# A change to a kernel

A Trainium2 kernel in Tile. Each change is traced through the code before it is run; then its result is given, and at the end why.

## The inputs

From the reference program:

~~~python
D_MODEL = 2048
BATCH = 1
SEQ = 256
DEPTH = 1
HEAD_DIM = 128
N_HEADS_A = 8
N_HEADS_B = 8
D_A = N_HEADS_A * HEAD_DIM
D_B = N_HEADS_B * HEAD_DIM
D_MIX = D_A + D_B
IDX_HEADS = 16
IDX_DIM = 64
DSA_TOPK_MAX = 256
MOBA_BLOCK = 256
MOBA_TOPK_MAX = 3
DSA_Q_CHUNK = 64
MOBA_Q_CHUNK = 16
RMS_EPS = 1e-6
NEG_INF = -1e30
COL_WIDTHS = [D_A, D_A, D_A, D_A,
              IDX_HEADS * IDX_DIM, IDX_DIM, IDX_HEADS,
              D_B, D_B, D_B, D_B]
D_IN = sum(COL_WIDTHS)
COL_SPLITS = [int(s) for s in np.cumsum(COL_WIDTHS)[:-1]]
kernel_name = "hybrid_dsa_moba_adaln_block"
_drawn_inputs = setup_inputs
def setup_inputs(seed: int = 0) -> dict:
    key = jax.random.key(seed)
    ks = jax.random.split(key, 12)
    nrm = jax.random.normal
    x = nrm(ks[0], (BATCH, SEQ, D_MODEL), jnp.float32)
    c = nrm(ks[1], (BATCH, D_MODEL), jnp.float32)
    w_ada = nrm(ks[2], (DEPTH, D_MODEL, 3 * D_MODEL), jnp.float32) * (0.5 * D_MODEL ** -0.5)
    b_ada = 0.01 * nrm(ks[3], (DEPTH, 3 * D_MODEL), jnp.float32)
    g_norm = 1.0 + 0.02 * nrm(ks[4], (DEPTH, D_MODEL), jnp.float32)
    w_in = nrm(ks[5], (DEPTH, D_MODEL, D_IN), jnp.float32) * D_MODEL ** -0.5
    q_norm_a = 1.0 + 0.02 * nrm(ks[6], (DEPTH, HEAD_DIM), jnp.float32)
    k_norm_a = 1.0 + 0.02 * nrm(ks[7], (DEPTH, HEAD_DIM), jnp.float32)
    k_norm_idx = 1.0 + 0.02 * nrm(ks[8], (DEPTH, IDX_DIM), jnp.float32)
    q_norm_b = 1.0 + 0.02 * nrm(ks[9], (DEPTH, HEAD_DIM), jnp.float32)
    k_norm_b = 1.0 + 0.02 * nrm(ks[10], (DEPTH, HEAD_DIM), jnp.float32)
    w_out = nrm(ks[11], (DEPTH, D_MIX, D_MODEL), jnp.float32) * D_MIX ** -0.5
    return {"x": x, "c": c, "w_ada": w_ada, "b_ada": b_ada, "g_norm": g_norm, "w_in": w_in,
            "q_norm_a": q_norm_a, "k_norm_a": k_norm_a, "k_norm_idx": k_norm_idx,
            "q_norm_b": q_norm_b, "k_norm_b": k_norm_b, "w_out": w_out}
def setup_inputs(seed=0):
    import zlib
    import numpy as np
    out = dict(_drawn_inputs(seed))
    spreads = {}
    factors = {'b_ada': 7.178,
     'g_norm': 5.366,
     'q_norm_a': 8.0,
     'k_norm_a': 8.0,
     'k_norm_idx': 7.349,
     'q_norm_b': 8.0,
     'k_norm_b': 8.0}
    for name, (base, spread) in spreads.items():
        noise = np.random.default_rng([zlib.crc32(name.encode()), seed]).standard_normal(out[name].shape)
        drawn = base * np.exp(spread * noise) if base else spread * noise
        out[name] = __import__('jax').numpy.asarray(drawn.astype(out[name].dtype))
    for name, factor in factors.items():
        out[name] = (out[name] * factor).astype(out[name].dtype)
    return out
~~~

## The kernel

This version passes the check below.

~~~python
from contextlib import ExitStack, contextmanager
import concourse.bass as bass
import concourse.tile as tile
from concourse import mybir
from concourse.masks import make_identity
from concourse._compat import with_exitstack
F32 = mybir.dt.float32
F32R = mybir.dt.float32r
AF = mybir.ActivationFunctionType
ALU = mybir.AluOpType
P = 128
L = 256
D = 2048
KT = D // P
DIN = 9296
HD = 128
EPS = 1e-6
BIG = 2.56e32
NEG = -1e30
DONE = -3e38
TOPK = 64
COLS = {
    "i0": (4096, 384), "i1": (4480, 384), "i2": (4864, 336),
    "qa0": (0, 512), "qa1": (512, 512), "ka0": (1024, 512), "ka1": (1536, 512),
    "va0": (2048, 512), "va1": (2560, 512), "za0": (3072, 512), "za1": (3584, 512),
    "qb0": (5200, 512), "qb1": (5712, 512), "kb0": (6224, 512), "kb1": (6736, 512),
    "vb0": (7248, 512), "vb1": (7760, 512), "zb0": (8272, 512), "zb1": (8784, 512),
}
QUADS = ["b0", "b1", "a0", "a1"]
FINAL = ["i2", "i0", "i1"] + [c + q for q in QUADS for c in "zqkv"]
ORDER = ([c + q for q in QUADS[1:] for c in "zqkv"] + ["i2", "i0", "i1"] + [c + QUADS[0] for c in "zqkv"])
EDGES = [0, 1] + list(range(2, KT + 1, 2))
CHUNKS = list(zip(EDGES, EDGES[1:]))
NC = len(CHUNKS)
ADA_AT, ADA_FIRST, ADA_GAP, ADA_LAG, GATE_AT, GATE_GAP = 4, 4, 5.5, 2, 150, 8
NO_WAIT = mybir.DependencyInfo(mybir.DependencyClass.NoSync, mybir.DependencyReason.DATA)
@with_exitstack
def hybrid_block(ctx: ExitStack, tc: tile.TileContext, x, cols, w_ada_t, w_in, w_out, out):
    nc = tc.nc
    consts = ctx.enter_context(tc.tile_pool(name="consts", bufs=1))
    hp = ctx.enter_context(tc.tile_pool(name="hp", bufs=27))
    up = ctx.enter_context(tc.tile_pool(name="up", bufs=37))
    rawp = ctx.enter_context(tc.tile_pool(name="rawp", bufs=4))
    wsp = ctx.enter_context(tc.tile_pool(name="wsp", bufs=4))
    work = ctx.enter_context(tc.tile_pool(name="work", bufs=2))
    psum = ctx.enter_context(tc.tile_pool(name="psum", bufs=1, space=bass.MemoryType.PSUM))
    def u_tile(name, dt=F32, shape=(P, 512)):
        return up.tile(list(shape), dt, tag="u", name=name)
    def h_tile(name, dt=F32):
        return hp.tile([P, L], dt, tag="h", name=name)
    def mm_tile(name):
        return psum.tile([P, 512], F32, tag="mm", bufs=4, name=name)
    def ps_tile(tag, name):
        return psum.tile([P, 512], F32, tag=tag, bufs=1, name=name)
    last_on = {}
    @contextmanager
    def in_order():
        traced = nc.cur_bb.bb.instructions
        n = len(traced)
        yield
        for ins in traced[n:]:
            if ins.engine in last_on:
                tc.add_manual_dep(ins, last_on[ins.engine].name, NO_WAIT, reason="in_order")
            last_on[ins.engine] = ins
    cc = consts.tile([P, 85], F32, name="cc")
    nc.sync.dma_start(cc, cols)
    ident = consts.tile([P, P], F32, name="ident")
    make_identity(nc, ident)
    mhalf = consts.tile([P, 8], F32, name="mhalf")
    nc.vector.memset(mhalf, -0.5)
    dist_i = work.tile([P, 384], mybir.dt.int32, name="dist_i", tag="at", bufs=4)
    nc.gpsimd.iota(dist_i[:, :P], pattern=[[-1, P]], base=0, channel_multiplier=1)
    nc.gpsimd.iota(dist_i[:, P:], pattern=[[-1, L]], base=P, channel_multiplier=1)
    dist = consts.tile([P, 384], F32, name="dist")
    nc.vector.tensor_copy(dist, dist_i)
    sc = consts.tile([P, 384], F32, name="sc")
    nc.gpsimd.memset(sc, 0.0)
    for lo, n, b in ((0, P, 0), (P, L, P)):
        for tl, fill in ((dist, BIG), (sc, NEG)):
            nc.gpsimd.affine_select(out=tl[:, lo:lo + n], in_=tl[:, lo:lo + n], pattern=[[-1, n]],
                                    compare_op=ALU.is_ge, fill=fill, base=b, channel_multiplier=1)
    dista = consts.tile([P, 384], F32, name="dista")
    c_col, bmod, gcol, bgate = cc[:, 0:16], cc[:, 16:48], cc[:, 48:64], cc[:, 69:85]
    kidx_col = cc[:, 68:69]
    s_col = consts.tile([P, 16], F32, name="s_col")
    tnh = consts.tile([P, 16], F32, name="tnh")
    nc.scalar.activation(tnh, c_col, AF.Tanh, scale=0.5)
    nc.vector.scalar_tensor_tensor(s_col, tnh, 1.0, c_col, op0=ALU.add, op1=ALU.mult)
    nc.vector.tensor_scalar(s_col, s_col, 0.5, None, op0=ALU.mult)
    s_row = consts.tile([P, D], F32, name="s_row")
    for n in range(4):
        pt = mm_tile(f"pts{n}")
        for k in range(4):
            nc.tensor.transpose(pt[:, k * P:(k + 1) * P], s_col[:, 4 * n + k:4 * n + k + 1].to_broadcast([P, P]),
                                ident)
        with in_order():
            nc.vector.tensor_copy(s_row[:, n * 512:(n + 1) * 512], pt)
    for k0, k1 in CHUNKS:
        one = bmod[:, k0 + k1:2 * k1]
        nc.gpsimd.tensor_scalar(one, one, 1.0, None, op0=ALU.add)
    gneg = {}
    for i, g in enumerate("ab"):
        gt = consts.tile([P, 1], F32, name=f"gneg{g}")
        nc.vector.scalar_tensor_tensor(gt, cc[:, 64 + 2 * i:65 + 2 * i], -(HD ** -0.5),
                                       cc[:, 65 + 2 * i:66 + 2 * i], op0=ALU.mult, op1=ALU.mult)
        gneg[g] = gt
    def rsqrt(dst, ssq, n):
        nc.gpsimd.tensor_scalar(dst, ssq, 1.0 / n, EPS, op0=ALU.mult, op1=ALU.add)
        nc.gpsimd.tensor_tensor(dst, dst, mhalf[:, :dst.shape[1]], op=ALU.pow)
    w_in_r = w_in.rearrange("(k p) n -> p k n", p=P)
    w_out_r = w_out.rearrange("(k p) n -> p k n", p=P)
    loads = []
    def ada_loads(c):
        ls = [dict(kind="ada", c=c, col=s * KT + k, to=("mod", c, s * (k1 - k0) + k - k0), h=(0, D))
              for k0, k1 in [CHUNKS[c]] for k in range(k0, k1) for s in range(2)]
        ls[-1]["end"] = c
        return ls
    def w_load(src, g, c0, w, kts, kset, first, last, start, final):
        return dict(kind="w", src=src, g=g, c0=c0, w=w, kts=kts, kset=kset, first=first, last=last,
                    start=start, final=final)
    loads += ada_loads(0)
    half = dict(loads[-1])
    loads[-1]["h"], half["h"], half["to"] = (0, D // 2), (D // 2, D), ("mod", 0, "half")
    del loads[-1]["end"]
    loads.append(half)
    ada = [ld for c in range(1, NC) for ld in ada_loads(c)]
    gates = [dict(kind="ada", col=2 * KT + j, to=("gate", j // 4, j % 4), h=(0, D)) for j in range(KT)]
    for n in range(4):
        gates[4 * n + 3]["end"] = NC + n
    known, ready = CHUNKS[0][1], []
    pos = {g: 0 for g in ORDER}
    n_kt, ada_at, gate_at = 0, ADA_AT, GATE_AT
    def between():
        nonlocal ada_at, gate_at
        if ada and n_kt >= ada_at:
            for _ in range(ADA_FIRST if ada_at == ADA_AT else 1):
                ld = ada.pop(0)
                loads.append(ld)
                if "end" in ld:
                    ready.append((n_kt + ADA_LAG, CHUNKS[ld["end"]][1]))
            ada_at += ADA_GAP
        elif gates and n_kt >= gate_at:
            loads.append(gates.pop(0))
            gate_at += GATE_GAP
    turn = list(ORDER)
    while turn:
        while ready and (ready[0][0] <= n_kt or known == pos[turn[0]]):
            known = ready.pop(0)[1]
            if known == KT:
                turn.sort(key=FINAL.index)
        g = turn.pop(0)
        c0, w = COLS[g]
        seg0, end = pos[g], known
        assert end > seg0
        gs = [c + g[1:] for c in "zqkv"]
        if g[0] == "z" and end == seg0 + 1 and [pos[o] for o in gs] == 4 * [seg0]:
            between()
            turn = [o for o in turn if o not in gs]
            members = [w_load(w_in_r, o, COLS[o][0], 512, [seg0], "h", True, True, seg0 == 0, end == KT)
                       for o in gs]
            loads.append(dict(kind="quad", quad=g[1:], k=seg0, members=members))
            n_kt += 4
            for o in gs:
                pos[o] = end
                if end < KT:
                    turn.append(o)
            continue
        for k in range(seg0, end, 4):
            n = min(4, end - k)
            between()
            loads.append(w_load(w_in_r, g, c0, w, list(range(k, k + n)), "h", k == seg0, k + n == end,
                                seg0 == 0, end == KT))
            n_kt += n * w / 512
        pos[g] = end
        if end < KT:
            turn.append(g)
    loads += gates
    yk = {"b0": range(8, 12), "b1": range(12, 16), "a0": range(0, 4), "a1": range(4, 8)}
    seq = [(0, QUADS[:3]), (1, QUADS[:3]), (0, QUADS[3:]), (1, QUADS[3:]), (2, QUADS), (3, QUADS)]
    for n, qs in seq:
        for q in qs:
            loads.append(w_load(w_out_r, f"o{n}", n * 512, 512, list(yk[q]), "y", q == QUADS[0],
                                q == QUADS[-1], True, True))
    n_start = 2 * CHUNKS[0][1] + 1
    loads.insert(n_start - 1, loads.pop(n_start))
    n_issued = 0
    late = []
    def issue(upto):
        nonlocal n_issued
        while n_issued < min(upto, len(loads)):
            ld = loads[n_issued]
            raw = rawp.tile([P, 2048], F32, tag="raw", name=f"raw{n_issued}")
            if ld["kind"] == "ada":
                h0, h1 = ld["h"]
                ld["v"] = raw[:, :h1 - h0]
                nc.sync.dma_start(ld["v"], w_ada_t[ld["col"] * P:(ld["col"] + 1) * P, h0:h1])
                while late:
                    nc.sync.dma_start(*late.pop(0))
            elif ld["kind"] == "quad":
                q, k = ld["quad"], ld["k"]
                base, off = 0 if q[0] == "a" else COLS["qb0"][0], 512 * int(q[1])
                v = raw.rearrange("p (c n) -> p c n", n=512)
                src = w_in[k * P:(k + 1) * P, base:base + 4096].rearrange("p (c n) -> p c n", n=1024)
                first_c = (COLS[ld["members"][0]["g"]][0] - base - off) // 1024
                if n_issued == n_start - 1:
                    nc.sync.dma_start(v[:, first_c:first_c + 1, :], src[:, first_c:first_c + 1, off:off + 512])
                    rest = [(lo, hi) for lo, hi in ((first_c + 1, 4), (0, first_c)) if hi > lo]
                    late.extend((v[:, lo:hi, :], src[:, lo:hi, off:off + 512]) for lo, hi in rest)
                else:
                    nc.sync.dma_start(v, src[:, :, off:off + 512])
                for m in ld["members"]:
                    c = (COLS[m["g"]][0] - base - off) // 1024
                    m["v"] = v[:, c:c + 1, :]
            else:
                kts, w = ld["kts"], ld["w"]
                v = raw[:, :len(kts) * w].rearrange("p (k n) -> p k n", n=w)
                nc.sync.dma_start(v, ld["src"][:, kts[0]:kts[-1] + 1, ld["c0"]:ld["c0"] + w])
                ld["v"] = v
            n_issued += 1
    mod = {}
    def gemv(ld):
        kind, c, i = ld["to"]
        if (kind, c) not in mod:
            mod[kind, c] = work.tile([P, 8], F32, name=f"m{kind}{c}", tag="m" + kind)
        i = 7 if i == "half" else i
        h0, h1 = ld["h"]
        nc.vector.tensor_tensor_reduce(out=ld["v"], in0=ld["v"], in1=s_row[:, h0:h1], scale=1.0, scalar=0.0,
                                       op0=ALU.mult, op1=ALU.add, accum_out=mod[kind, c][:, i:i + 1])
        if "end" in ld:
            ada_done.append(ld["end"])
    ada_done = []
    subs = []
    for li, ld in enumerate(loads):
        for m in ld.get("members", [ld] if ld["kind"] == "w" else []):
            n = len(m["kts"])
            parts = [(o, min(o + 2, n)) for o in range(0, n, 2)]
            for o, e in parts:
                subs.append(dict(li=li, ld=m, o=o, e=e, first=m["first"] and o == 0, last=m["last"] and e == n))
    next_load = 0
    def cast_hi(j):
        nonlocal next_load
        if j >= len(subs):
            return
        sb = subs[j]
        while next_load <= sb["li"]:
            issue(next_load + 4)
            if loads[next_load]["kind"] == "ada":
                gemv_todo.append(loads[next_load])
            next_load += 1
        flush_gemv()
        ld = sb["ld"]
        v = ld["v"][:, sb["o"]:sb["e"], :]
        n, w = v.shape[1], v.shape[2]
        hi = wsp.tile([P, 2, 512], F32R, tag="wh", name=f"wh{j}")
        nc.scalar.activation(hi[:, :n, :w], v, AF.Copy)
        sb["hi"] = hi
    def cast_lo(j):
        if j >= len(subs):
            return
        sb = subs[j]
        v = sb["ld"]["v"][:, sb["o"]:sb["e"], :]
        n, w = v.shape[1], v.shape[2]
        lo = wsp.tile([P, 2, 512], F32R, tag="wl", name=f"wl{j}")
        nc.vector.tensor_tensor(lo[:, :n, :w], v, sb["hi"][:, :n, :w].bitcast(F32), op=ALU.subtract)
        sb["lo"] = lo
    gemv_todo = []
    def flush_gemv():
        while gemv_todo:
            gemv(gemv_todo.pop(0))
    issue(1)
    xt = []
    for t in range(2):
        for j in range(4):
            xx = u_tile(f"x_{t}_{j}")
            nc.sync.dma_start(xx, x[t * P:(t + 1) * P, j * 512:(j + 1) * 512])
            xt.append(xx)
    ssx = consts.tile([P, 8], F32, name="ssx")
    rx = consts.tile([P, 2], F32, name="rx")
    def x_norm(t):
        for j in range(4):
            junk = work.tile([P, 512], F32, name=f"junkx{t}{j}", tag="big", bufs=2)
            with in_order():
                nc.scalar.activation(junk, xt[4 * t + j], AF.Square, accum_out=ssx[:, 4 * t + j:4 * t + j + 1])
        r = rx[:, t:t + 1]
        with in_order():
            nc.vector.tensor_reduce(r, ssx[:, 4 * t:4 * t + 4], axis=mybir.AxisListType.X, op=ALU.add)
            rsqrt(r, r, D)
    def x_scale(j):
        for t in range(2):
            if j == 0 and t == 1:
                nc.gpsimd.tensor_scalar(xt[4 * t + j], xt[4 * t + j], rx[:, t:t + 1], 0.0, op0=ALU.mult, op1=ALU.add)
            else:
                nc.scalar.activation(xt[4 * t + j], xt[4 * t + j], AF.Copy, scale=rx[:, t:t + 1])
    xnT, ptx = {}, {}
    def x_transpose(k2):
        pt = ptx[k2] = ps_tile(("tr", "s", "pt", "pv")[k2 % 4], f"ptx{k2}")
        for t in range(2):
            for i in range(2):
                k = 2 * k2 + i
                nc.tensor.transpose(pt[:, i * L + t * P:i * L + (t + 1) * P],
                                    xt[4 * t + k // 4][:, (k % 4) * P:(k % 4 + 1) * P], ident)
    def x_gain(k):
        xnT[k] = h_tile(f"xnT{k}")
        nc.scalar.activation(xnT[k], ptx[k // 2][:, k % 2 * L:(k % 2 + 1) * L], AF.Copy, scale=gcol[:, k:k + 1])
    hhi, hlo = {}, {}
    def start_mod():
        m = 2 * CHUNKS[0][1] - 1
        ss = mod["mod", 0]
        nc.vector.tensor_tensor(ss[:, :m], ss[:, :m], bmod[:, :m], op=ALU.add)
    def build_h(b):
        k0, k1 = CHUNKS[b]
        n = k1 - k0
        ss = mod["mod", b]
        if b == 0:
            m = 2 * n - 1
            nc.vector.scalar_tensor_tensor(ss[:, m:m + 1], ss[:, 7:8], ss[:, m:m + 1], bmod[:, m:m + 1],
                                           op0=ALU.add, op1=ALU.add)
        else:
            nc.vector.tensor_tensor(ss[:, :2 * n], ss[:, :2 * n], bmod[:, 2 * k0:2 * k1], op=ALU.add)
        for i in range(n):
            k = k0 + i
            sh, am = ss[:, i:i + 1], ss[:, n + i:n + i + 1]
            hhi[k] = h_tile(f"hhi{k}", F32R)
            if b == 0:
                nc.scalar.activation(hhi[k], xnT[k], AF.Identity, bias=sh, scale=am)
                nc.vector.tensor_scalar(xnT[k], xnT[k], am, sh, op0=ALU.mult, op1=ALU.add)
            else:
                nc.scalar.activation(xnT[k], xnT[k], AF.Identity, bias=sh, scale=am)
                nc.scalar.activation(hhi[k], xnT[k], AF.Copy)
            hlo[k] = h_tile(f"hlo{k}", F32R)
            nc.vector.tensor_tensor(hlo[k], xnT[k], hhi[k].bitcast(F32), op=ALU.subtract)
        yield 0
    gate_bc = {}
    def build_gate(n):
        gz = mod["gate", n]
        nc.vector.tensor_tensor(gz[:, :4], gz[:, :4], bgate[:, 4 * n:4 * n + 4], op=ALU.add)
        pm = ps_tile("pv", f"pgate{n}")
        for k in range(4):
            nc.tensor.transpose(pm[:, k * P:(k + 1) * P], gz[:, k:k + 1].to_broadcast([P, P]), ident)
        gate_bc[n] = u_tile(f"gate{n}")
        nc.scalar.activation(gate_bc[n], pm, AF.Copy)
        yield 0
    proj = {}
    quad = {}
    yT = {}
    kiT = consts.tile([P, L], F32, name="kiT")
    w2 = consts.tile([P, 32], F32, name="w2")
    sm = consts.tile([P, 64], F32, name="sm")
    def idx_k():
        for t in range(2):
            src = proj["i2", t]
            junk = work.tile([P, P], F32, name=f"junki{t}", tag="junk")
            nc.scalar.activation(junk[:, :64], src[:, 256:320], AF.Square, accum_out=sm[:, t:t + 1])
            nc.vector.tensor_scalar(w2[:, 16 * t:16 * t + 16], src[:, 320:336], 2.0 ** -5, None, op0=ALU.mult)
        rsqrt(sm[:, 2:4], sm[:, 0:2], 64)
        yield 0
        kk = work.tile([P, 384], F32, name="kk", tag="at", bufs=4)
        for t in range(2):
            for j in range(2):
                nc.scalar.activation(kk[:, t * P + j * 64:t * P + j * 64 + 64], proj["i2", t][:, 256:320],
                                     AF.Copy, scale=sm[:, 2 + t:3 + t])
        yield 0
        pt = ps_tile("pt", "ptk")
        for t in range(2):
            nc.tensor.transpose(pt[:, t * P:(t + 1) * P], kk[:, t * P:(t + 1) * P], ident)
        nc.scalar.activation(kiT, pt[:, :L], AF.Copy, scale=kidx_col)
        yield 0
    def idx_pair(p):
        yield ("need", [f"i{p // 3}"])
        g, c = f"i{p // 3}", (p % 3) * P
        pt = ps_tile("tr", f"ptq{p}")
        for t in range(2):
            nc.tensor.transpose(pt[:, t * P:(t + 1) * P], proj[g, t][:, c:c + P], ident)
        qi = work.tile([P, L], F32, name=f"qi{p}", tag="qi")
        nc.scalar.activation(qi, pt[:, :L], AF.Copy)
        yield 0
        for j in range(2):
            h = 2 * p + j
            ps = ps_tile("s" if j == 0 else "pv", f"lg{h}")
            r0 = 64 * j
            nc.tensor.matmul(ps[:, :P], qi[r0:r0 + 64, :P], kiT[r0:r0 + 64, :P], start=True, stop=True)
            nc.tensor.matmul(ps[:, P:384], qi[r0:r0 + 64, P:], kiT[r0:r0 + 64, :], start=True, stop=True)
            rl = work.tile([P, 384], F32, name=f"rl{h}", tag="at", bufs=4)
            nc.scalar.activation(rl, ps[:, :384], AF.Relu)
            for t, lo, hi in ((0, 0, P), (1, P, 384)):
                nc.vector.scalar_tensor_tensor(sc[:, lo:hi], rl[:, lo:hi], w2[:, 16 * t + h:16 * t + h + 1],
                                               sc[:, lo:hi], op0=ALU.mult, op1=ALU.add)
        yield 0
    def idx_top():
        m8 = work.tile([P, 16], F32, name="m8", tag="m8")
        for r in range(TOPK // 8):
            for t, lo, hi in ((0, 0, P), (1, P, 384)):
                nc.vector.max(m8[:, 8 * t:8 * t + 8], sc[:, lo:hi])
            for t, lo, hi in ((0, 0, P), (1, P, 384)):
                nc.vector.match_replace(out=sc[:, lo:hi], in_to_replace=m8[:, 8 * t:8 * t + 8],
                                        in_values=sc[:, lo:hi], imm_value=DONE)
            yield 0
        nc.vector.tensor_scalar(dista, sc, DONE * 0.5, BIG, op0=ALU.is_ge, op1=ALU.mult)
        nc.vector.tensor_tensor(dista, dista, dist, op=ALU.add)
        yield 0
    def chain(*gs):
        for g in gs:
            yield from g
    def prep(q, c):
        ssq = quad.setdefault((q, c), work.tile([P, 16], F32, name=f"ss{c}{q}", tag="ss", bufs=3))
        for t in range(2):
            for h in range(4):
                junk = work.tile([P, P], F32, name=f"j{c}{q}{t}{h}", tag="junk")
                nc.scalar.activation(junk, proj[c + q, t][:, h * HD:(h + 1) * HD], AF.Square,
                                     accum_out=ssq[:, 4 * t + h:4 * t + h + 1])
        rsqrt(ssq[:, 8:16], ssq[:, 0:8], HD)
        yield 1
        for t in range(2):
            for h in range(4):
                s = proj[c + q, t][:, h * HD:(h + 1) * HD]
                nc.scalar.activation(s, s, AF.Copy, scale=ssq[:, 8 + 4 * t + h:9 + 4 * t + h])
        yield 0
    def prep_z(q):
        for t in range(2):
            z = proj["z" + q, t]
            th = work.tile([P, 512], F32, name=f"th{q}{t}", tag="big", bufs=2)
            nc.scalar.activation(th, z, AF.Tanh, scale=0.5)
            nc.vector.scalar_tensor_tensor(z, th, 1.0, z, op0=ALU.add, op1=ALU.mult)
            yield 0
    def head(q, h):
        hs = slice(h * HD, (h + 1) * HD)
        hid = int(q[1]) * 4 + h
        name = f"{q}{h}"
        pt = ps_tile("tr", "tr" + name)
        for i, c in enumerate("qk"):
            for t in range(2):
                nc.tensor.transpose(pt[:, i * L + t * P:i * L + (t + 1) * P], proj[c + q, t][:, hs], ident)
        qk = work.tile([P, 512], F32, name="qk" + name, tag="qk", bufs=2)
        nc.vector.tensor_copy(qk[:, :L], pt[:, :L])
        nc.scalar.activation(qk[:, L:], pt[:, L:], AF.Copy, scale=gneg[q[0]])
        nb = work.tile([P, 384], F32, name="nb" + name, tag="nb", bufs=2)
        nc.gpsimd.tensor_scalar(nb, dista if q[0] == "a" else dist, 2.0 ** -(hid + 1), 0.0,
                                op0=ALU.mult, op1=ALU.add)
        yield 1
        ps = ps_tile("s", "s" + name)
        nc.tensor.matmul(ps[:, :P], qk[:, :P], qk[:, L:L + P], start=True, stop=True)
        nc.tensor.matmul(ps[:, P:384], qk[:, P:L], qk[:, L:], start=True, stop=True)
        ns = work.tile([P, 384], F32, name="ns" + name, tag="at", bufs=4)
        st = work.tile([P, 8], F32, name="st" + name, tag="st", bufs=4)
        for t, lo, hi in ((0, 0, P), (1, P, 384)):
            nc.vector.tensor_tensor_reduce(out=ns[:, lo:hi], in0=ps[:, lo:hi], in1=nb[:, lo:hi], scale=1.0,
                                           scalar=3e38, op0=ALU.add, op1=ALU.min, accum_out=st[:, t:t + 1])
        for t, lo, hi in ((0, 0, P), (1, P, 384)):
            nc.scalar.activation(ns[:, lo:hi], ns[:, lo:hi], AF.Exp, bias=st[:, t:t + 1], scale=-1.0,
                                 accum_out=st[:, 2 + t:3 + t])
        yield 1
        yield ("need", ["prepz" + q, "v" + q])
        pp = ps_tile("pt", "pt" + name)
        for i in range(3):
            nc.tensor.transpose(pp[:, i * P:(i + 1) * P], ns[:, i * P:(i + 1) * P], ident)
        pT = work.tile([P, 384], F32, name="pT" + name, tag="pT", bufs=2)
        nc.scalar.activation(pT, pp[:, :384], AF.Copy)
        nc.vector.reciprocal(st[:, 4:6], st[:, 2:4])
        for t in range(2):
            z = proj["z" + q, t][:, hs]
            nc.vector.tensor_scalar(z, z, st[:, 4 + t:5 + t], None, op0=ALU.mult)
        yield 1
        pv = ps_tile("pv", "pv" + name)
        nc.tensor.matmul(pv[:, :L], proj["v" + q, 0][:, hs], pT[:, :L], start=True, stop=False,
                         skip_group_check=True)
        nc.tensor.matmul(pv[:, P:L], proj["v" + q, 1][:, hs], pT[:, L:], start=False, stop=True,
                         skip_group_check=True)
        for t in range(2):
            nc.tensor.transpose(pv[:, L + t * P:L + (t + 1) * P], proj["z" + q, t][:, hs], ident)
        yg = work.tile([P, 512], F32, name="yg" + name, tag="yg", bufs=1)
        nc.scalar.activation(yg[:, :L], pv[:, L:], AF.Copy, scale=0.5)
        nc.vector.tensor_tensor(yg[:, L:], pv[:, :L], yg[:, :L], op=ALU.mult)
        k = (0 if q[0] == "a" else 8) + hid
        y = u_tile(f"yT{k}", F32R, (P, 2, L))
        nc.scalar.activation(y[:, 0, :], yg[:, L:], AF.Copy)
        nc.vector.tensor_tensor(y[:, 1, :], yg[:, L:], y[:, 0, :].bitcast(F32), op=ALU.subtract)
        yT[k] = y
        yield 0
    class Bg:
        def __init__(self):
            self.tasks = []
            self.done = set()
            self.now = 0
        def add(self, gen, mark=None, after=()):
            self.tasks.append(dict(gen=gen, mark=mark, at=self.now, need=set(after)))
        def step(self, budget):
            self.now += 1
            for t in list(self.tasks):
                if budget <= 0:
                    break
                if t["at"] > self.now or not t["need"] <= self.done:
                    continue
                if self.advance(t):
                    budget -= 1
        def advance(self, t):
            try:
                r = next(t["gen"])
            except StopIteration:
                self.tasks.remove(t)
                if t["mark"]:
                    self.done.add(t["mark"])
                return False
            if isinstance(r, tuple):
                t["need"] = set(r[1])
                if t["need"] <= self.done:
                    return self.advance(t)
                return True
            t["at"] = self.now + 1 + r
            return True
        def drain(self, mark):
            while mark not in self.done:
                n = len(self.done)
                before = self.now
                self.now += 1
                for t in list(self.tasks):
                    if t["need"] <= self.done:
                        self.advance(t)
                        if mark in self.done:
                            break
                assert self.now - before < 1000
    bg_q = Bg()
    LA = 2
    def start_gemv(i):
        nonlocal next_load
        issue(i + 4)
        with in_order():
            gemv(loads[i])
        next_load = i + 1
    for i in range(n_start - 1):
        start_gemv(i)
        if i == 0:
            x_norm(0)
            x_norm(1)
            with in_order():
                x_scale(0)
                x_transpose(0)
    issue(n_start + 4)
    next_load = n_start
    with in_order():
        cast_hi(0)
        cast_lo(0)
        x_gain(0)
        start_mod()
        x_scale(1)
        for k in range(1, CHUNKS[0][1]):
            x_gain(k)
    start_gemv(n_start)
    with in_order():
        for k2 in range(1, 4):
            x_transpose(k2)
        for _ in build_h(0):
            pass
    ada_done.remove(0)
    with in_order():
        for j in range(1, LA):
            cast_hi(j)
            cast_lo(j)
        for k in range(CHUNKS[0][1], 4):
            x_gain(k)
        x_scale(2)
        x_scale(3)
    acc_ps = {}
    n_heads = 0
    started = set()
    def evac(ld):
        g, w = ld["g"], ld["w"]
        if ld["kset"] == "h":
            for t in range(2):
                ps = acc_ps.pop((g, t))
                if ld["start"]:
                    proj[g, t] = u_tile(f"p_{g}_{t}")
                    nc.scalar.activation(proj[g, t][:, :w], ps[:, :w], AF.Copy)
                else:
                    nc.vector.tensor_tensor(proj[g, t][:, :w], ps[:, :w], proj[g, t][:, :w], op=ALU.add)
        else:
            n = int(g[1])
            for t in range(2):
                ps = acc_ps.pop((g, t))
                o = xr[n, t]
                w = 256 if n == 3 and t == 1 else 512
                for c in range(0, 512, w):
                    tmp = work.tile([P, 512], F32, name=f"o{n}{t}{c}", tag="big", bufs=2)
                    nc.vector.tensor_tensor(tmp[:, :w], ps[:, c:c + w], gate_bc[n][:, c:c + w], op=ALU.mult)
                    nc.vector.tensor_tensor(o[:, c:c + w], tmp[:, :w], o[:, c:c + w], op=ALU.add)
                    nc.sync.dma_start(out[t * P:(t + 1) * P, n * 512 + c:n * 512 + c + w], o[:, c:c + w])
    xr = {}
    pend = []
    since = 99
    def start_heads(gap):
        nonlocal since
        since += 1
        live = len([1 for tk in bg_q.tasks if tk["mark"] and tk["mark"].startswith("hd")])
        if pend and live < 3 and since >= gap:
            q, h = pend[0]
            need = {"prepq" + q, "prepk" + q} | ({"top"} if q[0] == "a" else set())
            if need <= bg_q.done:
                pend.pop(0)
                bg_q.add(head(q, h), f"hd{q}{h}")
                since = 0
    def group_done(g):
        if g[0] == "i":
            bg_q.done.add(g)
        if g == "i2":
            bg_q.add(chain(idx_k(), *[idx_pair(p) for p in (6, 7, 0, 1, 2, 3, 4, 5)], idx_top()), "top")
        if g[0] in "qk" and g[1] in "ab":
            bg_q.add(prep(g[1:], g[0]), "prep" + g)
        if g[0] == "k" and g[1] in "ab":
            pend.extend((g[1:], h) for h in range(4))
        if g[0] == "v":
            bg_q.done.add(g)
        if g[0] == "z":
            bg_q.add(prep_z(g[1:]), "prepz" + g[1:])
    total = len(subs)
    for j in range(total):
        sb = subs[j]
        ld = sb["ld"]
        if 1 <= j <= 4:
            with in_order():
                x_transpose(3 + j)
                for k in range(3 * j + 1, 3 * j + 4):
                    x_gain(k)
        if ld["kset"] == "h":
            for c, (k0, k1) in enumerate(CHUNKS[1:], 1):
                if k0 <= ld["kts"][-1] and k0 not in hhi:
                    bg_q.drain(f"h{c}")
        if ld["kset"] == "y" and "xload" not in started:
            started.add("xload")
            for n in range(4):
                for t in range(2):
                    xr[n, t] = u_tile(f"xr{n}{t}")
                    nc.scalar.dma_start(xr[n, t], x[t * P:(t + 1) * P, n * 512:(n + 1) * 512])
        cast_hi(j + LA)
        cast_lo(j + LA)
        for c in ada_done:
            if c < NC:
                bg_q.add(build_h(c), f"h{c}")
            else:
                bg_q.add(build_gate(c - NC), f"gate{c - NC}")
        ada_done.clear()
        w = ld["w"]
        g = ld["g"]
        if sb["first"]:
            for t in range(2):
                acc_ps[g, t] = mm_tile(f"mm_{ld['kset']}{ld['kts'][0]}_{g}_{t}")
        if ld["kset"] == "y":
            for k in ld["kts"][sb["o"]:sb["e"]]:
                while k not in yT:
                    bg_q.now += 1
                    for tk in list(bg_q.tasks):
                        if tk["need"] <= bg_q.done:
                            bg_q.advance(tk)
                    start_heads(1)
        ks = list(enumerate(ld["kts"][sb["o"]:sb["e"]]))
        order = [(i, k, t) for t in range(2) for i, k in ks] if sb["last"] else [(i, k, t) for i, k in ks for t in range(2)]
        for i, k, t in order:
            ps = acc_ps[g, t][:, :w]
            ts_ = slice(t * P, (t + 1) * P)
            if ld["kset"] == "h":
                a_hi, a_lo = hhi[k][:, ts_], hlo[k][:, ts_]
            else:
                a_hi, a_lo = yT[k][:, 0, ts_], yT[k][:, 1, ts_]
            st = sb["first"] and i == 0
            en = sb["last"] and i == len(ks) - 1
            nc.tensor.matmul(ps, a_hi, sb["hi"][:, i, :w], start=st, stop=False)
            nc.tensor.matmul(ps, a_hi, sb["lo"][:, i, :w], start=False, stop=False)
            nc.tensor.matmul(ps, a_lo, sb["hi"][:, i, :w], start=False, stop=en)
        if sb["last"]:
            if ld["kset"] == "y":
                bg_q.drain(f"gate{ld['g'][1]}")
            evac(ld)
            if ld["kset"] == "h" and ld["final"]:
                group_done(g)
        start_heads(3)
        bg_q.step(9)
    assert not bg_q.tasks and not pend
def kernel(x, c, w_ada, b_ada, g_norm, w_in, q_norm_a, k_norm_a, k_norm_idx, q_norm_b, k_norm_b, w_out):
    import numpy as np
    import concourse.bacc as bacc
    from concourse.bass_utils import run_bass_kernel_spmd
    def col(a):
        return np.asarray(a).reshape(-1, P).T
    b = np.asarray(b_ada).reshape(3, D)
    bmod = np.concatenate([col(b[i])[:, k0:k1] for k0, k1 in CHUNKS for i in range(2)], axis=1)
    ki = np.asarray(k_norm_idx).reshape(64, 1)
    cols = np.ascontiguousarray(np.concatenate(
        [col(c), bmod, col(g_norm), col(q_norm_a), col(k_norm_a), col(q_norm_b),
         col(k_norm_b), np.concatenate([ki, ki], axis=0), col(b[2])], axis=1))
    arrays = {
        "in_x": np.ascontiguousarray(np.asarray(x).reshape(L, D)),
        "in_cols": cols,
        "in_w_ada_t": np.ascontiguousarray(np.asarray(w_ada).reshape(D, 3 * D).T),
        "in_w_in": np.ascontiguousarray(np.asarray(w_in).reshape(D, DIN)),
        "in_w_out": np.ascontiguousarray(np.asarray(w_out).reshape(D, D)),
    }
    nc = bacc.Bacc("TRN2", target_bir_lowering=False, num_devices=1)
    args = [nc.dram_tensor(n, a.shape, mybir.dt.from_np(a.dtype), kind="ExternalInput").ap()
            for n, a in arrays.items()]
    args.append(nc.dram_tensor("out_0", (L, D), F32, kind="ExternalOutput").ap())
    with tile.TileContext(nc) as tc:
        hybrid_block(tc, *args)
    r = run_bass_kernel_spmd(nc, [arrays], core_ids=[0])
    return r.results[0]["out_0"].reshape(1, L, D)
~~~

## The check

Each version is built for the chip and then run in the instruction-level simulator with its race detector on. The run must end, and the outputs must be finite and agree with the reference within bounds. A version can fail by a data race, a semaphore race, a deadlock, NaN or inf, wrong values, a read of memory that it has not written, or a refusal by the build. The simulator fills memory that was never written with NaN and refuses most reads of bytes that still belong to an earlier tile. Tile gives a tile its slot at its first write; tiles of one tag take their slots in the order in which the code first writes them, while other ready work may be reordered; a deadlock over slots is found when the kernel is built. The race detector takes semaphore waits and drains, with what follows from them, as order. Queue order serves between TensorE's matmuls and transposes, except in the row-tile case below; on another engine it does not order a compute instruction's write after an earlier compute instruction's read, whatever the distance. It also counts as data races, when nothing orders them, two engines on one PSUM bank and 32-partition quadrant, reads included; two matmuls from different row tiles of one tiling mode into one bank and quadrant; and two Pool instructions in which different Q7 cores both read or both write the same 16 partitions, the cores being counted from each operand's start partition. A wait on an engine's compute instruction covers its earlier compute instructions. Most reads of SBUF or PSUM bytes last written under another tensor's name are refused, padding included.

## Change 1, to the kernel above

~~~diff
--- before.py
+++ after.py
@@ -33,6 +33,7 @@
 CHUNKS = list(zip(EDGES, EDGES[1:]))
 NC = len(CHUNKS)
 ADA_AT, ADA_FIRST, ADA_GAP, ADA_LAG, GATE_AT, GATE_GAP = 4, 4, 5.5, 2, 150, 8
+SYNC = mybir.DependencyInfo(mybir.DependencyClass.Sync, mybir.DependencyReason.DATA)
 NO_WAIT = mybir.DependencyInfo(mybir.DependencyClass.NoSync, mybir.DependencyReason.DATA)
 @with_exitstack
 def hybrid_block(ctx: ExitStack, tc: tile.TileContext, x, cols, w_ada_t, w_in, w_out, out):
@@ -176,9 +177,12 @@
             turn.append(g)
     loads += gates
     yk = {"b0": range(8, 12), "b1": range(12, 16), "a0": range(0, 4), "a1": range(4, 8)}
-    seq = [(0, QUADS[:3]), (1, QUADS[:3]), (0, QUADS[3:]), (1, QUADS[3:]), (2, QUADS), (3, QUADS)]
-    for n, qs in seq:
-        for q in qs:
+    for q in QUADS:
+        for o in (0, 2):
+            loads.append(w_load(w_out_r, "o0", 0, 1024, list(yk[q])[o:o + 2], "y", q == QUADS[0] and o == 0,
+                                q == QUADS[-1] and o == 2, True, True))
+    for n in (2, 3):
+        for q in QUADS:
             loads.append(w_load(w_out_r, f"o{n}", n * 512, 512, list(yk[q]), "y", q == QUADS[0],
                                 q == QUADS[-1], True, True))
     n_start = 2 * CHUNKS[0][1] + 1
@@ -233,9 +237,15 @@
     for li, ld in enumerate(loads):
         for m in ld.get("members", [ld] if ld["kind"] == "w" else []):
             n = len(m["kts"])
-            parts = [(o, min(o + 2, n)) for o in range(0, n, 2)]
+            step = 1024 // m["w"] if m["w"] > 512 else 2
+            parts = [(o, min(o + step, n)) for o in range(0, n, step)]
             for o, e in parts:
                 subs.append(dict(li=li, ld=m, o=o, e=e, first=m["first"] and o == 0, last=m["last"] and e == n))
+    def cols_of(ld, sb):
+        v = ld["v"][:, sb["o"]:sb["e"], :]
+        if ld["w"] > 512:
+            v = v.rearrange("p k (c n) -> p (k c) n", n=512)
+        return v
     next_load = 0
     def cast_hi(j):
         nonlocal next_load
@@ -249,7 +259,7 @@
             next_load += 1
         flush_gemv()
         ld = sb["ld"]
-        v = ld["v"][:, sb["o"]:sb["e"], :]
+        v = cols_of(ld, sb)
         n, w = v.shape[1], v.shape[2]
         hi = wsp.tile([P, 2, 512], F32R, tag="wh", name=f"wh{j}")
         nc.scalar.activation(hi[:, :n, :w], v, AF.Copy)
@@ -258,7 +268,7 @@
         if j >= len(subs):
             return
         sb = subs[j]
-        v = sb["ld"]["v"][:, sb["o"]:sb["e"], :]
+        v = cols_of(sb["ld"], sb)
         n, w = v.shape[1], v.shape[2]
         lo = wsp.tile([P, 2, 512], F32R, tag="wl", name=f"wl{j}")
         nc.vector.tensor_tensor(lo[:, :n, :w], v, sb["hi"][:, :n, :w].bitcast(F32), op=ALU.subtract)
@@ -560,6 +570,7 @@
         x_scale(2)
         x_scale(3)
     acc_ps = {}
+    last_in = {}
     n_heads = 0
     started = set()
     def evac(ld):
@@ -639,7 +650,13 @@
         ada_done.clear()
         w = ld["w"]
         g = ld["g"]
-        if sb["first"]:
+        pair = [(g, t) for t in range(2)]
+        if w > 512:
+            pair = [(f"o{i}", t) for i in range(2) for t in range(2)]
+        if sb["first"] and w > 512:
+            for o, t in pair:
+                acc_ps[o, t] = mm_tile(f"mm_y{ld['kts'][0]}_{o}_{t}")
+        elif sb["first"]:
             for t in range(2):
                 acc_ps[g, t] = mm_tile(f"mm_{ld['kset']}{ld['kts'][0]}_{g}_{t}")
         if ld["kset"] == "y":
@@ -652,6 +669,25 @@
                     start_heads(1)
         ks = list(enumerate(ld["kts"][sb["o"]:sb["e"]]))
         order = [(i, k, t) for t in range(2) for i, k in ks] if sb["last"] else [(i, k, t) for i, k in ks for t in range(2)]
+        if w > 512:
+            k = ks[0][1]
+            for b in range(4):
+                for p in range(3):
+                    for r0 in (0, 64):
+                        b2 = (b + r0 // 32) % 4
+                        o, t = pair[b2]
+                        rs, ts_ = slice(r0, r0 + 64), slice(t * P, (t + 1) * P)
+                        fresh = (r0 == 0) == (b2 < 2)
+                        nc.tensor.matmul(acc_ps[o, t], yT[k][rs, p // 2, ts_],
+                                         sb["lo" if p == 1 else "hi"][rs, int(o[1]), :],
+                                         start=sb["first"] and fresh and p == 0,
+                                         stop=sb["last"] and not fresh and p == 2)
+                        ins = nc.cur_bb.bb.instructions[-1]
+                        if p == 0 and b2 in last_in and last_in[b2][0] != r0:
+                            tc.add_manual_dep(ins, last_in[b2][1].name, SYNC, reason="bank")
+                        if p == 2:
+                            last_in[b2] = r0, ins
+            order = []
         for i, k, t in order:
             ps = acc_ps[g, t][:, :w]
             ts_ = slice(t * P, (t + 1) * P)
@@ -666,8 +702,13 @@
             nc.tensor.matmul(ps, a_lo, sb["hi"][:, i, :w], start=False, stop=en)
         if sb["last"]:
             if ld["kset"] == "y":
-                bg_q.drain(f"gate{ld['g'][1]}")
-            evac(ld)
+                for o in ("o0", "o1") if w > 512 else (g,):
+                    bg_q.drain(f"gate{o[1]}")
+            if w > 512:
+                evac(dict(ld, g="o0", w=512))
+                evac(dict(ld, g="o1", w=512))
+            else:
+                evac(ld)
             if ld["kset"] == "h" and ld["final"]:
                 group_done(g)
         start_heads(3)
~~~

### Trace

1. Hunks in order.
- `SYNC`: a new dependency class, used between PE instructions.
- `seq` is replaced. Each quad gives two "o0" loads of w=1024 with two k tiles each. n=2 and n=3 keep w=512. Touches `raw`.
- `parts`/`cols_of`: wide subs hold one k tile, viewed as [P, 2, 512].
- `cast_hi`/`cast_lo` read through `cols_of`, tags wh/wl.
- `last_in`: a record per bank.
- `pair` and the allocation: four `mm` tiles at the first wide sub.
- The wide matmul loop: row halves 0 and 64, 24 matmuls per sub, with manual edges.
- Evacuation: both gates are drained, then `evac` runs twice.

2. Loads. `list(yk[q])[o:o+2]` gives b0: [8,9], [10,11], and at the end a1: [4,5], [6,7]. In `issue`, `raw[:, :len(kts)*w]` is 2·1024 = 2048 columns, exactly the tile. The source is `w_out_r[:, 8:10, 0:1024]`, inside D=2048. `first` is set only on b0 with o==0, `last` only on a1 with o==2. Every k of 0..15 occurs once. n=2,3 cover output columns 1024..2047.

3. Casts. step = 1024//1024 = 1, so parts are (0,1), (1,2). `cols_of` takes [P,1,1024] and regroups to (k c)=2, n=512. With k of size 1 the strides merge, and they would anyway (1024 = 2·512). Output `hi[:, :2, :512]` fills the tile. For narrow loads step is 2, also at w=384 and 336, and the view is unchanged. Column block 0 belongs to o0 and block 1 to o1, matching `int(o[1])`.

4. Could the raw ring of 4 slots block? When `cast_hi(j+2)` first reaches load li, `issue(li+4)` issues up to load li+3, which takes the slot of li-1. Both subs of li-1 had both casts written earlier, since `cast_lo(j+1)` belongs to the previous iteration. Wide loads have two subs, like the old four-k loads. No cycle.

5. PSUM space. Tags: mm 4 banks, tr, s, pt, pv one each, 8 in all. At the first wide sub four mm tiles are wanted. The last projection group, from quad a1, was popped by `evac` in an earlier iteration, and all h loads precede y loads, so no group holds a bank awaiting later code. While the wide group is open, heads use tr/s/pt/pv and `build_gate` uses pv; none needs mm. o2 starts after both `evac` calls are written. No slot deadlock here.

6. Wide loop by hand. pair = (o0,0), (o0,1), (o1,0), (o1,1).
- b=0: rows 0 to bank 0, rows 64 to bank 2 (64//32 = 2), alternating for p=0,1,2.
- b=1: rows 0 to bank 1, rows 64 to bank 3.
- b=2: rows 0 to bank 2, rows 64 to bank 0.
- b=3: rows 0 to bank 3, rows 64 to bank 1.
Each bank receives both row halves, three products each. Terms: p=0 is yT hi · hi, p=1 is yT hi · lo, p=2 is `p // 2` = 1, yT lo · hi. These are the old three products, summed over 128 rows in two halves.

7. Flags. `fresh = (r0 == 0) == (b2 < 2)`: rows 0 are fresh on banks 0,1 and rows 64 on banks 2,3, which are the first visitors by step 6. start falls once per bank, at p=0 of the first sub. stop falls on the second visitor at p=2 of the last sub, the last write to each bank. The start covers all 128 output partitions and the full bank, so both halves accumulate over set bits. Could a second start wipe a partial sum? Each bank has only one.

8. Row-tile collisions. The PSUM page of the Trainium skill says two TensorE writes from different row tiles of one tiling mode into one bank × quadrant collide, and that software has to order them. Switches within a sub: bank 2 goes from rows 64 (b=0) to rows 0 (b=2). At b=2, p=0, `last_in[2]` is (64, ins), unequal to 0, so an edge is added. Bank 0 goes rows 0 to rows 64 at b=2: edge. Banks 3 and 1 at b=3: edges. Next sub, b=0: rows 0 on bank 0 finds (64, ...), rows 64 on bank 2 finds (0, ...): edges; b=1 likewise. In the first sub the fresh visits find no entry and need none. p=1 and p=2 follow p=0 on the queue in the same row tile. The matmul page says matmuls start and complete in program order, so waiting on the previous visitor's p=2 covers its p=0 and p=1.

9. Is the edge attached properly? `ins = nc.cur_bb.bb.instructions[-1]` immediately after the matmul is that matmul; fp32r loads its own weights. Argument order (later instruction, earlier name) equals that in `in_order`. The class is Sync, not NoSync, so it asks for a wait. Might an existing queue-order edge between the same two mask it? `in_order` adds NoSync edges on pairs that already carry real data dependencies on VectorE, such as `cast_lo` chains, so edges combine there; a NoSync to Sync combination is not exhibited in the printed code. This stays a residual doubt. The edge points backwards in trace order, so no cycle arises.

10. Scheduler reordering. Each bank's writes form a dependency chain, so visits to one bank cannot swap. Independent banks may interleave, but a cross-row pair on one bank always has its edge. The heads' full-array matmuls go to other banks. `idx_pair` uses rows 0 on "s" and rows 64 on "pv", also other banks.

11. Operand legality. yT[k] is F32R [P,2,L]; `[rs, p//2, ts_]` gives 64×128 stationary. wh/wl `[rs, c, :]` gives 64×512 moving. Both start at partition 0 or 64, both F32R. Output is [128,512] F32, one bank. `idx_pair` shows 64-row matmuls at partition 64, in F32. For float32r the Trainium skill mentions that the column group is forced full, and here M=128 is full anyway.

12. u slots (37). xr is still allocated at the first y sub. Gate loads still precede y loads, so gate tasks are added as before. Old subs ahead of the first a1 need: 3 quads·2 n·2 = 12; new: 3 quads·2 loads·2 = 12. a0 is needed at sub 8 rather than 4, so its heads are forced no earlier; the head order in `pend` is unchanged. At the last a1 head: 8 xr + 16 yT + 4 gates + 8 proj = 36, below 37. Before it, a0 and a1 projections may overlap, with the same queue and the same pace of steps as before. No new holder of u slots appears; the old o0/o1 subs released no yT either, since o2 and o3 read them later.

13. Evacuation. `drain` runs for gate0 and gate1 before `evac(dict(ld, g="o0", w=512))` and its twin. Each pops `acc_ps["o0",t]` or `["o1",t]`, reads gate_bc[0]/[1], and writes output columns 0..511 and 512..1023. The last bank writer is the one with stop, and the VectorE read follows it by dependency. o2's mm tiles wait for those reads. `order = []` skips the old loop; `group_done` still needs kset "h".

14. Weighing. Coverage, flags, views, banks and slots all close. The riskiest new access is the second row tile's first write into a bank. It is closed by `if p == 0 and b2 in last_in and last_in[b2][0] != r0` with the SYNC edge. What remains is whether that edge becomes a real wait on PE's own semaphore; if not, a bank conflict would be the failure. The forecast is that the version passes.

Verdict before the run: it passes the check (chance of passing: 80 in 100).

### Result

The version failed with a data race.

~~~text
PsumBankConflict: PSUM bank conflict (core 0): PE WRITE(mm_y8_o1_0_4399) and the earlier PE WRITE(mm_y8_o1_0_4399) both use PSUM bank 0, partitions 0-31, and nothing orders them: the earlier instruction is PE instruction #2096 and engine PE is only synchronized with PE instructions through #2087. PSUM collision: two Tensor Engine matmuls from different row tiles (stationary operands at SBUF partitions 64 and 0, tiling mode 64x128) write the same PSUM bank quadrant (partitions 0-127 and 0-127) without ordering. The PE array runs different row tiles of one tiling mode concurrently; on trn2 this is NRT error 1004 (PSUM_COLLISION) at 4 or more fp32 columns per matmul and silently wrong sums at 1-2 columns.
Prior Instruction I-4406 :  PE Matmult out=[dt.float32@mm_y8_o1_0_4399_set:[[512, 128], [1, 512]]] in=[dt.float32r@wh160_4313_set+66048:[[1024, 64], [1, 512]], dt.float32r@yT8_2849_set+33024:[[512, 64], [1, 128]]] start_tensor_calc=False stop_tensor_calc=False tile_size=(64, 128) tile_position=(64, 0) 
Current Instruction I-4413 :  PE Matmult out=[dt.float32@mm_y8_o1_0_4399_set:[[512, 128], [1, 512]]] in=[dt.float32r@wh160_4313_set+512:[[1024, 64], [1, 512]], dt.float32r@yT8_2849_set:[[512, 64], [1, 128]]] start_tensor_calc=False stop_tensor_calc=False tile_size=(64, 128) tile_position=(0, 0) 
~~~

## Trying a fix

Steps 9 and 14 name it: the `SYNC` edge gave no PE wait. I-4406 (#2096, rows 64, b=0, p=2) and I-4413 (rows 0, b=2, p=0) share `mm_y8_o1_0`; synchronization reaches #2087. A VectorE rewrite between halves supplies order; alternating halves spares the sub boundary.

~~~diff
--- before.py
+++ after.py
@@ -34,5 +34,4 @@
 NC = len(CHUNKS)
 ADA_AT, ADA_FIRST, ADA_GAP, ADA_LAG, GATE_AT, GATE_GAP = 4, 4, 5.5, 2, 150, 8
-SYNC = mybir.DependencyInfo(mybir.DependencyClass.Sync, mybir.DependencyReason.DATA)
 NO_WAIT = mybir.DependencyInfo(mybir.DependencyClass.NoSync, mybir.DependencyReason.DATA)
 @with_exitstack
@@ -571,5 +570,4 @@
         x_scale(3)
     acc_ps = {}
-    last_in = {}
     n_heads = 0
     started = set()
@@ -672,5 +670,9 @@
         if w > 512:
             k = ks[0][1]
-            for b in range(4):
+            for n in range(4):
+                b = (n + 2 * sb["o"]) % 4
+                if n == 2:
+                    edge = sb["hi"][:, :, :1]
+                    nc.vector.tensor_copy(edge, edge.bitcast(F32))
                 for p in range(3):
                     for r0 in (0, 64):
@@ -678,14 +680,8 @@
                         o, t = pair[b2]
                         rs, ts_ = slice(r0, r0 + 64), slice(t * P, (t + 1) * P)
-                        fresh = (r0 == 0) == (b2 < 2)
                         nc.tensor.matmul(acc_ps[o, t], yT[k][rs, p // 2, ts_],
                                          sb["lo" if p == 1 else "hi"][rs, int(o[1]), :],
-                                         start=sb["first"] and fresh and p == 0,
-                                         stop=sb["last"] and not fresh and p == 2)
-                        ins = nc.cur_bb.bb.instructions[-1]
-                        if p == 0 and b2 in last_in and last_in[b2][0] != r0:
-                            tc.add_manual_dep(ins, last_in[b2][1].name, SYNC, reason="bank")
-                        if p == 2:
-                            last_in[b2] = r0, ins
+                                         start=sb["first"] and n < 2 and p == 0,
+                                         stop=sb["last"] and n >= 2 and p == 2)
             order = []
         for i, k, t in order:
~~~

The copy overwrites `hi` columns read by all four first-half visits, so VectorE waits for PE; every p=0 visit after the switch reads those columns and waits for VectorE. The next sub starts with the same row half on each bank. Start and stop follow `n`. The rewritten values are already rounded, and no slot is added. Risks are the small in-place float32r copy and a fault hidden behind the first conflict. Chance of passing: 84 in 100.

The patched version passed the check.

The pass confirms that a path through VectorE orders the row tiles. What Tile did with the `SYNC` edge, and why no wait came of it, stays unshown. The patch cures the fault with somewhat more order than needed: one copy holds every second-half visit behind all four banks, giving up that overlap. The 64-row split and wide loads remain. No run tested the copy or the alternation alone, and the patched version was not run on a chip.

## Why change 1 failed

The deciding rule is in the message and on the Trainium skill's PSUM page: different row tiles of one tiling mode must be synchronised before writing one bank and quadrant. Program order of matmuls does not replace that. Before the change each product used all 128 rows, so a bank of the output projection met one row tile and queue order was enough.

On a chip the PSUM page measured error 1004 at 4 or more columns for such writes, and here there are 512. Whether this pair, seven matmuls apart, would overlap there was not shown. The repaired version on a chip: not run.

The trace in hindsight. Step 8 listed the right switches but closed them with "edge is added", taking the edge for a wait. Its use of "matmuls start and complete in program order" to cover p=0 and p=1 holds only behind a real wait on p=2, and there was none. Step 9 said the Sync class "asks for a wait" and left only an edge-merging doubt, though both ends sit on PE. The check's own text says queue order serves between TensorE's matmuls and transposes, "except in the row-tile case below". Nothing printed showed a same-engine edge on PE turning into a semaphore wait. All edges in `in_order` are `NO_WAIT` and prove nothing about SYNC.

Step 9's example was also wrong. Successive `cast_lo` calls write different tiles and need not depend on each other; in `build_h(0)`, the `tensor_scalar` on `xnT` and the subtraction that reads it do. Step 14 named the right risk, yet said that the `SYNC` edge closed it and forecast a pass. The patched version needs no manual edge, since its order comes from reads and writes of `hi` that Tile tracks.

To carry over. When a change splits a matmul into row tiles that share a PSUM bank and quadrant, look for a completion wait that really reaches PE between the tiles. A manual dependency between two PE instructions, even of class Sync, was not one here; a path through another engine was.
